# A change to a kernel

A Trainium2 kernel in Tile. Each change is traced through the code before it is run; then its result is given, and at the end why.

## The inputs

From the reference program:

~~~python
D_MODEL = 1024
BATCH = 1
SEQ = 128
DEPTH = 2
DEC_BATCH = 1
DEC_SEQ = 256
PAST_LEN = 128
GRID_W = 64
MIX_WIDTH = D_MODEL
A_WIDTH = MIX_WIDTH // 2
A_HEADS = 4
A_V_DIM = A_WIDTH // A_HEADS
A_QK_DIM = A_V_DIM // 2
B_WIDTH = MIX_WIDTH // 4
C_WIDTH = MIX_WIDTH - A_WIDTH - B_WIDTH
C_GROUPS = 4
C_GROUP_DIM = C_WIDTH // C_GROUPS
CHUNK = 128
CONV_W = 3
D_FF = 4 * D_MODEL
Q_BLOCK = 128
ROPE_BASE = 10000.0
ROPE_AXIS_DIM = A_QK_DIM // 2
IN_WIDTH = 3 * A_WIDTH + 3 * B_WIDTH + 2 * C_WIDTH
EPS = 1e-6
kernel_name = 'hybrid_diffattn_conv_chunkmlp_prefix_dit'
_drawn_inputs = setup_inputs
def setup_inputs(seed: int = 0) -> dict:
    key = jax.random.key(seed)
    ks = jax.random.split(key, 24)
    n = lambda k, s, sc: jax.random.normal(k, s, jnp.float32) * sc
    return {
        'x_prompt': n(ks[0], (BATCH, SEQ, D_MODEL), 1.0),
        'x_sample': n(ks[1], (DEC_BATCH, DEC_SEQ, D_MODEL), 1.0),
        'cache_k': n(ks[2], (DEC_BATCH, DEPTH, PAST_LEN, A_HEADS, 2 * A_QK_DIM), 1.0),
        'cache_v': n(ks[3], (DEC_BATCH, DEPTH, PAST_LEN, A_HEADS, A_V_DIM), 1.0),
        'c': n(ks[4], (DEC_BATCH, D_MODEL), 1.0),
        'c_ctx': n(ks[5], (D_MODEL,), 1.0),
        'w_mod': n(ks[6], (DEPTH, D_MODEL, 6 * D_MODEL), 0.5 * D_MODEL ** -0.5),
        'b_mod': n(ks[7], (DEPTH, 6 * D_MODEL), 0.02),
        'norm_mix': 1.0 + n(ks[8], (DEPTH, D_MODEL), 0.02),
        'norm_mlp': 1.0 + n(ks[9], (DEPTH, D_MODEL), 0.02),
        'w_in': n(ks[10], (DEPTH, D_MODEL, IN_WIDTH), D_MODEL ** -0.5),
        'lam_q1': n(ks[11], (DEPTH, A_QK_DIM), 0.1),
        'lam_k1': n(ks[12], (DEPTH, A_QK_DIM), 0.1),
        'lam_q2': n(ks[13], (DEPTH, A_QK_DIM), 0.1),
        'lam_k2': n(ks[14], (DEPTH, A_QK_DIM), 0.1),
        'subln': 1.0 + n(ks[15], (DEPTH, A_V_DIM), 0.02),
        'conv_w': n(ks[16], (DEPTH, CONV_W, B_WIDTH), CONV_W ** -0.5),
        'conv_b': n(ks[17], (DEPTH, B_WIDTH), 0.02),
        'w_s': n(ks[18], (DEPTH, C_GROUPS, CHUNK, CHUNK), CHUNK ** -0.5),
        'b_s': 1.0 + n(ks[19], (DEPTH, C_GROUPS, CHUNK), 0.02),
        'w_out': n(ks[20], (DEPTH, MIX_WIDTH, D_MODEL), MIX_WIDTH ** -0.5),
        'w_up': n(ks[21], (DEPTH, D_MODEL, D_FF), D_MODEL ** -0.5),
        'w_down': n(ks[22], (DEPTH, D_FF, D_MODEL), D_FF ** -0.5),
        'norm_final': 1.0 + n(ks[23], (D_MODEL,), 0.02),
    }
def setup_inputs(seed=0):
    import zlib
    import numpy as np
    out = dict(_drawn_inputs(seed))
    spreads = {}
    factors = {'norm_mix': 2.843,
     'norm_mlp': 4.576,
     'lam_q1': 6.32,
     'lam_k1': 6.1,
     'lam_q2': 7.442,
     'lam_k2': 8.0,
     'subln': 64.0,
     'conv_b': 24.869,
     'b_s': 25.344,
     'norm_final': 8.447,
     'cache_k': 8.0,
     'cache_v': 8.0}
    for name, (base, spread) in spreads.items():
        noise = np.random.default_rng([zlib.crc32(name.encode()), seed]).standard_normal(out[name].shape)
        drawn = base * np.exp(spread * noise) if base else spread * noise
        out[name] = __import__('jax').numpy.asarray(drawn.astype(out[name].dtype))
    for name, factor in factors.items():
        out[name] = (out[name] * factor).astype(out[name].dtype)
    return out
~~~

## The kernel

This version passes the check below. Lines that stand in the diff are not repeated here, as marked.

~~~python
import math
from contextlib import ExitStack
import concourse.bass as bass
import concourse.tile as tile
from concourse import mybir
from concourse._compat import with_exitstack
F32 = mybir.dt.float32
F32R = mybir.dt.float32r
AF = mybir.ActivationFunctionType
ALU = mybir.AluOpType
AX = mybir.AxisListType
P = 128
DM = 1024
KT = DM // P
DEPTH = 2
TP = 128
TS = 256
T = TP + TS
NH = 4
GRID_W = 64
EPS = 1e-6
FT = 4 * DM // P
HALF = FT // 2
GROUPS = ((0, 0, TP), (1, TP, T))
S_BMOD, S_NMIX, S_NMLP, S_SUBLN, S_CW, S_CB = 0, 48, 56, 64, 65, 71
# ... lines 26 to 38 stand in the diff
    work = ctx.enter_context(tc.tile_pool(name="work", bufs=2))
    ps = ctx.enter_context(tc.tile_pool(name="ps", bufs=1, space=bass.MemoryType.PSUM))
# ... lines 41 to 55 stand in the diff
    sct = const.tile([P, KT, 32], F32, name="sct")
    nc.vector.memset(sct, 0.0)
    se = const.tile([P, KT, 2], F32, name="se")
    nc.scalar.activation(se, c_sb, AF.Exp, scale=-1.0)
    nc.vector.tensor_scalar_add(se, se, 1.0)
    nc.vector.reciprocal(se, se)
    nc.vector.tensor_mul(sct[:, :, 0:2], c_sb, se)
    state = {"chunk": 0}
    def raw_chunk(src):
# ... lines 65 to 77 stand in the diff
        return ps.tile([P, 512], F32, tag="acc", name=name, bufs=4)
    def misc_tile(name="misc"):
        return ps.tile([P, 512], F32, tag="misc", name=name, bufs=3)
    def mm3(out, w, a, wsl, asl, first, last):
        (wh, wl), (ah, al) = w, a
        mm(out, wh[wsl], ah[asl], start=first, stop=False)
        mm(out, wh[wsl], al[asl], start=False, stop=False)
        mm(out, wl[wsl], ah[asl], start=False, stop=last)
# ... lines 86 to 132 stand in the diff
        elif dt == 1:
            stat["acc"] = work.tile([P, T], F32, name="sacc", bufs=1)
# ... lines 135 to 152 stand in the diff
        return y
# ... lines 154 to 160 stand in the diff
            )
        for g, a, b in GROUPS:
            nc.scalar.activation(hh[:, dt, a:b], t[:, a:b], AF.Identity, bias=shift[:, dt, g : g + 1])
        for g, a, b in GROUPS:
            nc.vector.scalar_tensor_tensor(
                hl[:, dt, a:b], t[:, a:b], shift[:, dt, g : g + 1], hh[:, dt, a:b].bitcast(F32),
                ALU.add, ALU.subtract,
            )
    def scaled(dt, scale):
        for g, a, b in GROUPS:
            nc.scalar.activation(hh[:, dt, a:b], x[:, dt, a:b], AF.Identity, scale=scale[:, dt, g : g + 1])
        for g, a, b in GROUPS:
            nc.vector.scalar_tensor_tensor(
                hl[:, dt, a:b], x[:, dt, a:b], scale[:, dt, g : g + 1], hh[:, dt, a:b].bitcast(F32),
                ALU.mult, ALU.subtract,
            )
    def shift_columns(shift):
        nc.scalar.copy(hh[:, :, T:TE], shift)
        nc.vector.tensor_sub(hl[:, :, T:TE], shift, hh[:, :, T:TE].bitcast(F32))
    def residual(dt, pacc, gate):
        for g, a, b in GROUPS:
# ... lines 182 to 200 stand in the diff
                for tt in range(T // P):
                    ah = a[0][:, kt, tt * P : tt * P + P]
                    al = a[1][:, kt, tt * P : tt * P + P]
                    o = out[tt][:, 0:width]
                    mm(o, ah, wh[:, cols], start=(kt == 0), stop=False)
                    mm(o, ah, wl[:, cols], start=False, stop=False)
                    mm(o, al, wh[:, cols], start=False, stop=(kt == KT - 1))
        return out
    zp = [const.tile([P, T + 3], F32, name=f"zp{i}") for i in range(2)]
# ... lines 210 to 221 stand in the diff
        nc.vector.reduce_sum(s2, pr, axis=AX.X)
        nc.scalar.activation(s2, s2, AF.Exp)
        nc.vector.tensor_sub(neg_lam[:, d : d + 1], s2[:, 1:2], s2[:, 0:1])
# ... lines 225 to 301 stand in the diff
                )
            nc.vector.reciprocal(s, s)
            nc.vector.tensor_scalar_mul(s[:, 1:2], s[:, 1:2], neg_lam[:, d : d + 1])
            nc.vector.tensor_scalar_mul(e[:, 1, 0:nk], e[:, 1, 0:nk], s[:, 1:2])
            nc.vector.scalar_tensor_tensor(e[:, 0, 0:nk], e[:, 0, 0:nk], s[:, 0:1], e[:, 1, 0:nk], ALU.mult, ALU.add)
            return e
        at_tiles = {}
        def transpose_unit(h, u, e):
            nk = TP if u == 0 else T
            pt = misc_tile("pt")
            for j in range(nk // P):
                nc.tensor.transpose(pt[:, j * P : j * P + P], e[:, 0, j * P : j * P + P], ident)
            if u == 0:
                at_tiles[h] = (
                    work.tile([P, P], F32, name="atp"),
                    work.tile([P, 3, TS], F32, name="ats"),
                )
                nc.scalar.copy(at_tiles[h][0], pt[:, 0:P])
            else:
                nc.scalar.copy(
                    at_tiles[h][1][:, :, (u - 1) * P : u * P], pt[:, 0:T].rearrange("p (j q) -> p j q", j=3)
                )
        def attend_out(h):
            atp, ats = at_tiles[h]
            cols = slice(h * P, h * P + P)
            po = misc_tile("po")
            mm(po[:, 0:TP], v_t[:, 0, cols], atp, start=True, stop=True)
            for j, vv in enumerate((cv_t[:, cols], v_t[:, 1, cols], v_t[:, 2, cols])):
                mm(po[:, TP:T], vv, ats[:, j, :], start=(j == 0), stop=(j == 2))
# ... lines 331 to 344 stand in the diff
            for u in range(3):
                e = attend_unit(h, u)
                transpose_unit(h, u, e)
            attend_out(h)
        def conv(ct):
# ... lines 350 to 355 stand in the diff
                nc.vector.tensor_mul(z[:, s0 + off : s1 + off], px[:, s0:s1], gc[:, s0:s1])
            w = lambda i: sm[:, lay + S_CW + 2 * i + ct : lay + S_CW + 2 * i + ct + 1]
            b = sm[:, lay + S_CB + ct : lay + S_CB + ct + 1]
            cz = work.tile([P, T + 1], F32, name="cz", tag="tB", bufs=2)
# ... lines 360 to 378 stand in the diff
                g = 2 * ct + g2
# ... lines 380 to 418 stand in the diff
            scaled(dt, amlp[d])
            stat_tile(dt)
        order = (4, 5, 0, 1, 2, 6, 7, 3)
        for i0 in range(0, KT, 2):
            wts = [chunk() for _ in range(2)]
# ... lines 424 to 430 stand in the diff
        rstd = None
        for f in range(2):
            ah = wpool.tile([P, HALF, T], F32R, tag="hidH", name="ah")
            al = wpool.tile([P, HALF, T], F32R, tag="hidL", name="al")
# ... lines 435 to 453 stand in the diff
                pt = acc_tile("pdn")
                for c in range(2):
                    w = chunk()
                    for k in range(8):
# ... lines 458 to 475 stand in the diff
    return np.ascontiguousarray(w[:, cols : cols + P].reshape(KT, P, P).transpose(1, 0, 2)).reshape(P, 1024)
def _pack(inp):
    import numpy as np
    A = {k: np.asarray(v) for k, v in inp.items()}
# ... lines 480 to 493 stand in the diff
                chunks.append(_tiles(w, base + ct * P))
        wv = w[:, VS0 : VS0 + 256].reshape(2, 4, P, 256).transpose(0, 2, 1, 3)
        chunks += list(wv.reshape(2, P, 1024))
        for ct in range(2):
            chunks.append(_tiles(w, U0 + ct * P))
        for i in range(KT):
            chunks.append(_tiles(A["w_out"][d], i * P))
        for f in range(2):
            for i in range(HALF):
                chunks.append(_tiles(A["w_up"][d], (f * HALF + i) * P))
            for dt in range(KT):
                for c in range(2):
# ... lines 506 to 532 stand in the diff
                    (tok % GRID_W).astype(np.float32)[None] * inv[:, None]])
    cos, sin = np.cos(ang), np.sin(ang)
    cs = np.stack([cos, cos], 1).reshape(64, TS)
    sn = np.stack([-sin, sin], 1).reshape(64, TS)
    out["rope"] = np.stack([np.tile(cs, (2, 1)), np.tile(sn, (2, 1))], 1).astype(np.float32)
    out["ident"] = np.eye(P, dtype=np.float32)
    return {k: np.ascontiguousarray(v) for k, v in out.items()}
def kernel(**inputs):
    import numpy as np
    import concourse.bacc as bacc
    from concourse.bass_utils import run_bass_kernel_spmd
    packed = _pack(inputs)
    nc = bacc.Bacc("TRN2", target_bir_lowering=False, num_devices=1)
    arrays, args = {}, []
    for name, a in packed.items():
        arrays[f"in_{name}_dram"] = a
        args.append(nc.dram_tensor(f"in_{name}_dram", a.shape, mybir.dt.from_np(a.dtype), kind="ExternalInput").ap())
    for i, (shape, dtype) in enumerate(_OUTS):
        args.append(nc.dram_tensor(f"out_{i}_dram", shape, mybir.dt.from_np(np.dtype(dtype)), kind="ExternalOutput").ap())
    with tile.TileContext(nc) as tc:
        dit_kernel(tc, *args)
    r = run_bass_kernel_spmd(nc, [arrays], core_ids=[0]).results[0]
    y = r["out_0_dram"].reshape(DM, T).T
    y_prompt = np.ascontiguousarray(y[:TP])[None]
    y_sample = np.ascontiguousarray(y[TP:])[None]
    new_k = np.ascontiguousarray(r["out_1_dram"].transpose(0, 3, 1, 2))[None]
    new_v = r["out_2_dram"].reshape(1, DEPTH, TP, NH, P)
    return y_prompt, y_sample, new_k, new_v
~~~

## The check

Each version is built for the chip and then run in the instruction-level simulator with its race detector on. The run must end, and the outputs must be finite and agree with the reference within bounds. A version can fail by a data race, a semaphore race, a deadlock, NaN or inf, wrong values, a read of memory that it has not written, or a refusal by the build. The simulator fills memory that was never written with NaN and refuses most reads of bytes that still belong to an earlier tile. Tile gives a tile its slot at its first write; tiles of one tag take their slots in the order in which the code first writes them, while other ready work may be reordered; a deadlock over slots is found when the kernel is built.

## Change 1, to the kernel above

~~~diff
--- before.py
+++ after.py
@@ -26,13 +26,10 @@
 S_LAYER = 73
 S_FINAL = DEPTH * S_LAYER
 S_ALL = S_FINAL + KT
-B_LAM, B_BS = 0, 256
-B_LAYER = 512
-B_ALL = DEPTH * B_LAYER
 Q0, K0, V0, GB0, GC0, XI0, U0, VS0 = 0, 512, 1024, 1536, 1792, 2048, 2304, 2560
 TE = T + 2
 @with_exitstack
-def dit_kernel(ctx, tc, xT, cT, wmod, wall, ck, cv, ws, small, big, rope, ident_in, yT, kT_out, v_out):
+def dit_kernel(ctx, tc, xT, cT, wmod, wmodT, wall, ck, cv, ws, lam, bs_in, small, rope, ident_in, yT, kT_out, v_out):
     nc = tc.nc
     const = ctx.enter_context(tc.tile_pool(name="const", bufs=1))
     wpool = ctx.enter_context(tc.tile_pool(name="wpool", bufs=1))
@@ -41,15 +38,15 @@
     mm = nc.tensor.matmul
     c_sb = const.tile([P, KT, 2], F32, name="c_sb")
     nc.sync.dma_start(c_sb, cT)
+    ident = const.tile([P, P], F32, name="ident")
+    nc.scalar.dma_start(ident, ident_in)
     x = const.tile([P, KT, T], F32, name="x")
     sm = const.tile([P, S_ALL], F32, name="sm")
-    bg = const.tile([P, B_ALL], F32, name="bg")
+    nc.scalar.dma_start(sm, small)
+    bs = const.tile([P, DEPTH, 2, P], F32, name="bs")
     rp = const.tile([P, 2, TS], F32, name="rp")
-    ident = const.tile([P, P], F32, name="ident")
     ones_d = const.tile([P, P], F32, name="ones_d")
     nc.vector.memset(ones_d, 1.0 / DM)
-    ones_h = const.tile([P, P], F32, name="ones_h")
-    nc.vector.memset(ones_h, 1.0 / P)
     eps_t = const.tile([P, 1], F32, name="eps_t")
     nc.vector.memset(eps_t, EPS)
     nc.scalar.preload_act_table_set("natural_log_exp_and_others")
@@ -65,13 +62,16 @@
         r = wpool.tile([P, 1024], F32, tag="raw", name="raw", bufs=6)
         nc.sync.dma_start(r, src)
         return r
-    def chunk():
+    def chunk(r=None):
         i = state["chunk"]
         state["chunk"] = i + 1
-        r = raw_chunk(wall[i])
-        hi = wpool.tile([P, 1024], F32R, tag="whi", name="whi", bufs=5)
+        if r is None:
+            r = raw_chunk(wall[i])
+        else:
+            nc.sync.dma_start(r, wall[i])
+        hi = wpool.tile([P, 1024], F32R, tag="whi", name="whi", bufs=4)
         nc.scalar.copy(hi, r)
-        lo = wpool.tile([P, 1024], F32R, tag="wlo", name="wlo", bufs=5)
+        lo = wpool.tile([P, 1024], F32R, tag="wlo", name="wlo", bufs=4)
         nc.vector.tensor_sub(lo, r, hi.bitcast(F32))
         return hi, lo
     def acc_tile(name="acc"):
@@ -86,47 +86,70 @@
     modv = [const.tile([P, 6, KT, 2], F32, name=f"modv{d}") for d in range(DEPTH)]
     amix = [const.tile([P, KT, 2], F32, name=f"amix{d}") for d in range(DEPTH)]
     amlp = [const.tile([P, KT, 2], F32, name=f"amlp{d}") for d in range(DEPTH)]
-    def mod_steps():
-        for d in range(DEPTH):
-            for pr in range(3):
-                pm = ps.tile([P, 512], F32, tag="mod", name="pm", bufs=1)
-                for kt in range(KT):
-                    w = [raw_chunk(wmod[d, pr, kt, i]) for i in range(2)]
-                    for j in range(4):
-                        mm(
-                            pm[32 * j : 32 * j + 32, :],
-                            sct[:, kt, :],
-                            w[j // 2][:, 512 * (j % 2) : 512 * (j % 2) + 512],
-                            start=(kt == 0),
-                            stop=(kt == KT - 1),
-                        )
-                    if kt < KT - 1:
-                        yield
-                tr = work.tile([P, 2 * KT, 32], F32, name="tr", bufs=1)
-                nc.vector.transpose(tr.rearrange("p a b -> p (a b)"), pm)
-                mv = modv[d][:, 2 * pr : 2 * pr + 2].rearrange("p a b g -> p (a b) g")
-                base = d * S_LAYER + S_BMOD + pr * 2 * KT
-                nc.vector.tensor_add(
-                    mv, tr[:, :, 0:2], sm[:, base : base + 2 * KT].unsqueeze(2).to_broadcast([P, 2 * KT, 2])
-                )
-                if pr != 1:
-                    o = d * S_LAYER + (S_NMIX if pr == 0 else S_NMLP)
+    def mod_done(d, v, base):
+        o = d * S_LAYER + S_BMOD + v * KT
+        nc.vector.tensor_add(modv[d][:, v], base, sm[:, o : o + KT].unsqueeze(2).to_broadcast([P, KT, 2]))
+        if v in (1, 4):
+            o = d * S_LAYER + (S_NMIX if v == 1 else S_NMLP)
+            nc.vector.scalar_tensor_tensor(
+                (amix if v == 1 else amlp)[d],
+                modv[d][:, v],
+                1.0,
+                sm[:, o : o + KT].unsqueeze(2).to_broadcast([P, KT, 2]),
+                ALU.add,
+                ALU.mult,
+            )
+    def mod_products():
+        for i, (d, v) in enumerate(MOD_PE):
+            pm = ps.tile([P, 256], F32, tag="mod", name="pm", bufs=1)
+            for kt in range(KT):
+                w = raw_chunk(wmod[i, kt])
+                for j in range(4):
+                    mm(
+                        pm[32 * j : 32 * j + 32, :],
+                        sct[:, kt, :],
+                        w[:, 256 * j : 256 * j + 256],
+                        start=(kt == 0),
+                        stop=(kt == KT - 1),
+                    )
+                if kt < KT - 1:
+                    yield
+            tr = work.tile([P, KT, 32], F32, name="tr", tag="rtmp", bufs=1)
+            nc.vector.transpose(tr.rearrange("p a b -> p (a b)"), pm)
+            mod_done(d, v, tr[:, :, 0:2])
+            yield
+    cb = const.tile([P, 2, DM], F32, name="cb")
+    def spread_silu():
+        for g in range(2):
+            for half in range(2):
+                dg = work.tile([P, 4, P], F32, name="dg", tag="e")
+                for i in range(4):
+                    nc.vector.tensor_scalar_mul(dg[:, i], ident, sct[:, 4 * half + i, g : g + 1])
+                pb = acc_tile("pb")
+                mm(pb, ones_d, dg.rearrange("p a b -> p (a b)"), start=True, stop=True)
+                nc.scalar.mul(cb[:, g, 512 * half : 512 * half + 512], pb, float(DM))
+    def mod_sums():
+        for i, (d, v) in enumerate(MOD_DVE):
+            mr = work.tile([P, KT, 2], F32, name="mr", bufs=2)
+            for dt in range(KT):
+                w = raw_chunk(wmodT[i, dt])
+                for g in range(2):
+                    junk = work.tile([P, DM], mybir.dt.bfloat16, name="junk", tag="rope", bufs=1)
                     nc.vector.scalar_tensor_tensor(
-                        (amix if pr == 0 else amlp)[d],
-                        modv[d][:, 1 if pr == 0 else 4],
-                        1.0,
-                        sm[:, o : o + KT].unsqueeze(2).to_broadcast([P, KT, 2]),
-                        ALU.add,
-                        ALU.mult,
+                        junk, w, 1.0, cb[:, g], ALU.mult, ALU.mult, accum_out=mr[:, dt, g : g + 1]
                     )
-                yield
-    mods = mod_steps()
-    def advance(n):
+                if dt < KT - 1:
+                    yield
+            mod_done(d, v, mr)
+            yield
+    products = mod_products()
+    sums = mod_sums()
+    def advance(steps, n=1):
         for _ in range(n):
-            next(mods, None)
+            next(steps, None)
     stat = {}
-    def stat_tile(dt):
-        sq = work.tile([P, T], F32, name="sq", tag="tA", bufs=5)
+    def stat_tile(dt, end=False):
+        sq = work.tile([P, T], F32, name="sq", tag="tA", bufs=4)
         nc.scalar.activation(sq, x[:, dt, :], AF.Square)
         if dt == 0:
             stat["sq0"] = sq
@@ -135,18 +158,21 @@
             nc.vector.scalar_tensor_tensor(stat["acc"], stat["sq0"], 8.0 * EPS, sq, ALU.add, ALU.add)
         elif dt < KT - 1:
             nc.gpsimd.tensor_add(stat["acc"], stat["acc"], sq)
+        elif end:
+            stat["last"] = sq
         else:
-            stat["last"] = sq
+            nc.vector.tensor_add(stat["acc"], stat["acc"], sq)
     def rsqrt_refined(y, a, ms):
         nc.vector.tensor_mul(a, y, y)
         nc.vector.scalar_tensor_tensor(a, a, -0.5, ms, ALU.mult, ALU.mult)
         nc.vector.scalar_tensor_tensor(y, a, 1.5, y, ALU.add, ALU.mult)
-    def rstd_of_x():
+    def rstd_of_x(end=False):
         pm = misc_tile("pstat")
-        mm(pm[:, 0:T], ones_d, stat["acc"], start=True, stop=False)
-        mm(pm[:, 0:T], ones_d, stat["last"], start=False, stop=True)
+        mm(pm[:, 0:T], ones_d, stat["acc"], start=True, stop=not end)
+        if end:
+            mm(pm[:, 0:T], ones_d, stat["last"], start=False, stop=True)
         y = work.tile([P, T], F32, name="rstd", bufs=1)
-        a = work.tile([P, T], F32, name="rtmp", bufs=1)
+        a = work.tile([P, T], F32, name="rtmp", tag="rtmp", bufs=1)
         nc.scalar.activation(y, pm[:, 0:T], AF.Ln)
         nc.scalar.activation(y, y, AF.Exp, scale=-0.5)
         rsqrt_refined(y, a, pm[:, 0:T])
@@ -154,7 +180,7 @@
     hh = const.tile([P, KT, TE], F32R, name="hh")
     hl = const.tile([P, KT, TE], F32R, name="hl")
     def normed(dt, rstd, scale, shift):
-        t = work.tile([P, T], F32, name="t", tag="tA", bufs=5)
+        t = work.tile([P, T], F32, name="t", tag="tA", bufs=4)
         for g, a, b in GROUPS:
             nc.vector.scalar_tensor_tensor(
                 t[:, a:b], x[:, dt, a:b], scale[:, dt, g : g + 1], rstd[:, a:b], ALU.mult, ALU.mult
@@ -182,19 +208,19 @@
             nc.vector.scalar_tensor_tensor(
                 x[:, dt, a:b], pacc[:, a:b], gate[:, dt, g : g + 1], x[:, dt, a:b], ALU.mult, ALU.add
             )
-    def proj_tiles(a, n=1, cols=T, name="acc"):
-        w = [chunk() for _ in range(n)]
+    def proj_tiles(a, n=1, cols=T, name="acc", w=None):
+        w = w or [chunk() for _ in range(n)]
         pt = [acc_tile(name) for _ in range(n)]
         for kt in range(KT):
             for i in range(n):
                 mm3(pt[i][:, 0:cols], w[i], a, (slice(None), slice(kt * P, kt * P + P)),
                     (slice(None), kt, slice(0, cols)), kt == 0, kt == KT - 1)
         return pt
-    def proj_tokens(a, width):
+    def proj_tokens(a, width, ws=()):
         out = [acc_tile("nat") for _ in range(T // P)]
         per = 1024 // width
         for c in range(KT // per):
-            wh, wl = chunk()
+            wh, wl = ws[c] if c < len(ws) else chunk()
             for i in range(per):
                 kt = c * per + i
                 cols = slice(i * width, i * width + width)
@@ -210,12 +236,13 @@
     for z in zp:
         nc.gpsimd.memset(z, 0.0)
     ZSEG = ((0, TP, 1), (TP, T, 2))
+    KSEG = ((0, 0, TP, 0), (1, TP, T, 2 * TP))
     neg_lam = const.tile([P, DEPTH], F32, name="neg_lam")
     subg = const.tile([P, DEPTH], F32, name="subg")
     def lambdas(d):
         li = 0.8 - 0.6 * math.exp(-0.3 * d)
-        o = d * B_LAYER + B_LAM
-        lv = bg[:, o : o + 256].rearrange("p (a b) -> p a b", b=64)
+        lv = work.tile([P, 4, 64], F32, name="lv", tag="e")
+        nc.sync.dma_start(lv, lam[d])
         pr = work.tile([P, 2, 64], F32, name="lpr", bufs=1)
         nc.vector.tensor_mul(pr, lv[:, 0::2, :], lv[:, 1::2, :])
         s2 = work.tile([P, 2], F32, name="ls", bufs=1)
@@ -225,77 +252,115 @@
         nc.vector.tensor_scalar_add(neg_lam[:, d : d + 1], neg_lam[:, d : d + 1], -li)
         s = d * S_LAYER + S_SUBLN
         nc.vector.tensor_scalar_mul(subg[:, d : d + 1], sm[:, s : s + 1], 1.0 - li)
-    advance(4)
-    nc.sync.dma_start(x, xT)
-    nc.sync.dma_start(sm, small)
-    for dt in range(KT):
-        stat_tile(dt)
-    rstd = rstd_of_x()
-    advance(4)
+    def shift_products(raws, shift):
+        sh = const.tile([P, KT, 32], F32, name="sh")
+        nc.vector.memset(sh, 0.0)
+        nc.vector.tensor_copy(sh[:, :, 0:2], shift)
+        sel = const.tile([P, 2], F32, name="sel")
+        nc.vector.reduce_sum(sel, ident.rearrange("p (j g) -> p g j", j=4)[:, 0:2], axis=AX.X)
+        pb = misc_tile("psh")
+        for r in range(2):
+            for j in range(4):
+                kt = 4 * r + j
+                mm(pb[32 * j : 32 * j + 32, :], sh[:, kt, :], raws[:, :, kt * P : kt * P + P], start=(r == 0), stop=(r == 1))
+        sb = work.tile([P, 512], F32, name="shb", tag="e")
+        nc.scalar.copy(sb, pb)
+        po = misc_tile("psb")
+        for i in range(4):
+            mm(po[:, 2 * i : 2 * i + 2], sb[:, i * P : i * P + P], sel, start=True, stop=True)
+        return po
     for d in range(DEPTH):
         lay = d * S_LAYER
         a = (hh, hl)
-        y = wpool.tile([P, 2, KT, T], F32R, tag="hidH", name="y")
-        yh, yl = y[:, 0], y[:, 1]
-        qkv = wpool.tile([P, HALF * T], F32, tag="hidL", name="qkv")
-        q_t = qkv[:, 0:1536].rearrange("p (h t) -> p h t", h=NH)
-        k_t = qkv[:, 1536:3584].rearrange("p (h t) -> p h t", h=NH)
-        v_t = qkv[:, 3584:5120].rearrange("p (n c) -> p n c", n=3)
-        cv_t = qkv[:, 5120:5632]
-        wsT = work.tile([P, NH, P], F32, name="wsT", bufs=1)
-        def small_loads():
-            if d == 0:
-                nc.sync.dma_start(rp, rope)
-                nc.sync.dma_start(ident, ident_in)
-                nc.sync.dma_start(bg, big)
-                for i in range(DEPTH):
-                    lambdas(i)
-            nc.sync.dma_start(k_t[:, :, TP : 2 * TP], ck[d])
-            nc.sync.dma_start(cv_t, cv[d])
-            nc.sync.dma_start(wsT, ws[d])
+        if d == 0:
+            raws = wpool.tile([P, 4, 1024], F32, tag="hidH", name="raws")
+            advance(products, KT)
+            w = [chunk(raws[:, i]) for i in range(2)]
+            for dt in range(KT):
+                nc.sync.dma_start(x[:, dt], xT[:, dt])
+            for dt in range(KT):
+                scaled(dt, amix[d])
+            spread_silu()
+            pre = proj_tiles(a, 2, T, "pkq", w)
+            for dt in range(KT):
+                stat_tile(dt)
+            w = [chunk(raws[:, i]) for i in range(2, 4)]
+            pre += proj_tiles(a, 2, T, "pkq", w)
+            rstd = rstd_of_x()
+            advance(products, KT)
+        else:
+            pre = proj_tiles(a, 2, TE, "pkq")
+            rstd = rstd_of_x()
+            pre += proj_tiles(a, 2, TE, "pkq")
+        y = wpool.tile([P, 2, KT, T], F32R, tag="hidH", name="y") if d > 0 else None
+        mix = wpool.tile([P, HALF * T], F32, tag="hidL", name="mix")
+        q_t = mix[:, 0:768].rearrange("p (h t) -> p h t", h=2)
+        k_t = mix[:, 768:1792].rearrange("p (h t) -> p h t", h=2)
+        v_t = mix[:, 1792:3328].rearrange("p (n c) -> p n c", n=3)
+        cv_t = mix[:, 3328:3840]
+        wsT = mix[:, 3840:4352].rearrange("p (g t) -> p g t", g=NH)
+        vsn = mix[:, 4352:5120].rearrange("p (n c) -> p n c", n=3)
         def split_y(i, yf):
-            nc.scalar.copy(yh[:, i], yf)
-            nc.vector.tensor_sub(yl[:, i], yf, yh[:, i].bitcast(F32))
+            nc.scalar.copy(y[:, 0, i], yf)
+            nc.vector.tensor_sub(y[:, 1, i], yf, y[:, 0, i].bitcast(F32))
         def rope_apply(t):
-            sh = work.tile([P, TS], F32, name="rsh")
+            rt = work.tile([P, 2, TS], F32, name="rt", tag="rope", bufs=1)
+            sh, t1 = rt[:, 0], rt[:, 1]
             nc.vector.stream_shuffle(sh, t, [(i + 16) % 32 for i in range(32)])
             nc.gpsimd.tensor_mul(sh, sh, rp[:, 1])
-            t1 = work.tile([P, TS], F32, name="rt1")
             nc.gpsimd.tensor_mul(t1, t, rp[:, 0])
             nc.gpsimd.tensor_add(t, t1, sh)
+        parts = {}
         def finish_qk(h):
-            rope_apply(k_t[:, h, 2 * TP :])
-            nc.sync.dma_start(kT_out[d, h], k_t[:, h, 0:TP])
-            rope_apply(q_t[:, h, TP:T])
-        KSEG = ((0, 0, TP, 0), (1, TP, T, 2 * TP))
+            q, k = q_t[:, h % 2], k_t[:, h % 2]
+            nc.sync.dma_start(k[:, TP : 2 * TP], ck[d, h])
+            nc.sync.dma_start(kT_out[d, h], k[:, 0:TP])
+            rope_apply(k[:, 2 * TP :])
+            rope_apply(q[:, TP:T])
+            qs = work.tile([P, 2, TS], F32R, name="qs")
+            kh = work.tile([P, 2, T], F32R, name="kh")
+            kl = work.tile([P, T], F32R, name="kl")
+            lo, hi = slice(0, 64), slice(64, 128)
+            for c, (own, other) in enumerate(((lo, hi), (hi, lo))):
+                nc.scalar.copy(qs[own, c], q[own, TP:T])
+                nc.scalar.copy(kh[own, c], k[own, TP:])
+                nc.scalar.copy(kh[other, c], k[own, TP:])
+                nc.vector.tensor_sub(qs[other, c], q[own, TP:T], qs[own, c].bitcast(F32))
+                nc.vector.tensor_sub(kl[own], k[own, TP:], kh[own, c].bitcast(F32))
+            parts[h] = qs, kh, kl
+        def qk_evict(h, pk, pq, rstd):
+            for g, s0, s1, off in KSEG:
+                nc.vector.tensor_mul(k_t[:, h % 2, off : off + s1 - s0], pk[:, s0:s1], rstd[:, s0:s1])
+            nc.vector.scalar_tensor_tensor(q_t[:, h % 2], pq[:, 0:T], 0.125, rstd, ALU.mult, ALU.mult)
+        def qk_shift(h, bias):
+            for g, s0, s1, off in KSEG:
+                kk = k_t[:, h % 2, off : off + s1 - s0]
+                nc.scalar.activation(kk, kk, AF.Identity, bias=bias[:, 2 * h, g : g + 1])
+                qq = q_t[:, h % 2, s0:s1]
+                nc.scalar.activation(qq, qq, AF.Identity, bias=bias[:, 2 * h + 1, g : g + 1])
         def qk_proj(h):
             (pk,) = proj_tiles(a, name="pk")
             for g, s0, s1, off in KSEG:
-                nc.scalar.copy(k_t[:, h, off : off + s1 - s0], pk[:, s0:s1])
+                nc.scalar.copy(k_t[:, h % 2, off : off + s1 - s0], pk[:, s0:s1])
+            advance(products, STEP[d])
             (pq,) = proj_tiles(a, name="pq")
-            nc.scalar.mul(q_t[:, h, :], pq[:, 0:T], 0.125)
-            finish_qk(h)
-        def qk_proj_scaled(h, rstd, pk, pq):
-            bias = work.tile([P, 2, 2], F32, name="bias", bufs=1)
-            nc.vector.tensor_copy(bias[:, 0], pk[:, T:TE])
-            nc.vector.tensor_scalar_mul(bias[:, 1], pq[:, T:TE], 0.125)
-            tk = work.tile([P, T], F32, name="tk", tag="tA", bufs=5)
-            nc.vector.tensor_mul(tk, pk[:, 0:T], rstd)
-            tq = work.tile([P, T], F32, name="tq", tag="tA", bufs=5)
-            nc.vector.scalar_tensor_tensor(tq, pq[:, 0:T], 0.125, rstd, ALU.mult, ALU.mult)
-            for g, s0, s1, off in KSEG:
-                nc.scalar.activation(k_t[:, h, off : off + s1 - s0], tk[:, s0:s1], AF.Identity, bias=bias[:, 0, g : g + 1])
-                nc.scalar.activation(q_t[:, h, s0:s1], tq[:, s0:s1], AF.Identity, bias=bias[:, 1, g : g + 1])
+            nc.scalar.mul(q_t[:, h % 2], pq[:, 0:T], 0.125)
             finish_qk(h)
         def attend_unit(h, u):
-            nk, k0 = (TP, 0) if u == 0 else (T, TP)
+            nk = TP if u == 0 else T
             nm = work.tile([P, 2], F32, name="nm")
-            e = work.tile([P, 2, T], F32, name="e")
+            e = work.tile([P, 2, T], F32, name="e", tag="e")
             s = work.tile([P, 2], F32, name="s")
+            qs, kh, kl = parts[h]
             for c in range(2):
                 sc = misc_tile("sc")
                 r = slice(64 * c, 64 * c + 64)
-                mm(sc[:, 0:nk], q_t[r, h, u * P : u * P + P], k_t[r, h, k0 : k0 + nk], start=True, stop=True)
+                if u == 0:
+                    mm(sc[:, 0:TP], q_t[r, h % 2, 0:TP], k_t[r, h % 2, 0:TP], start=True, stop=True)
+                else:
+                    cols = slice((u - 1) * P, u * P)
+                    mm(sc[:, 0:T], qs[:, c, cols], kh[:, c], start=True, stop=False)
+                    mm(sc[:, 0:T], qs[r, c, cols], kl[r], start=False, stop=True)
                 nc.vector.tensor_reduce(nm[:, c : c + 1], sc[:, 0:nk], AX.X, ALU.max, negate=True)
                 nc.scalar.activation(
                     e[:, c, 0:nk], sc[:, 0:nk], AF.Exp, bias=nm[:, c : c + 1], accum_out=s[:, c : c + 1]
@@ -331,14 +396,14 @@
             sq = work.tile([P, T], F32, name="osq", bufs=1)
             nc.scalar.activation(sq, po[:, 0:T], AF.Square)
             pm = misc_tile("pms")
-            mm(pm[:, 0:T], ones_h, sq, start=True, stop=True)
+            mm(pm[:, 0:T], ones_d, sq, start=True, stop=True)
             ms = work.tile([P, T], F32, name="oms", bufs=1)
-            nc.scalar.activation(ms, pm[:, 0:T], AF.Identity, bias=eps_t)
+            nc.scalar.activation(ms, pm[:, 0:T], AF.Identity, bias=eps_t, scale=float(DM // P))
             r = work.tile([P, T], F32, name="orr", bufs=1)
             nc.scalar.activation(r, ms, AF.Ln)
             nc.scalar.activation(r, r, AF.Exp, scale=-0.5)
             rsqrt_refined(r, sq, ms)
-            yf = work.tile([P, T], F32, name="yf", tag="tA", bufs=5)
+            yf = work.tile([P, T], F32, name="yf", tag="tA", bufs=4)
             nc.vector.scalar_tensor_tensor(yf, po[:, 0:T], subg[:, d : d + 1], r, ALU.mult, ALU.mult)
             split_y(h, yf)
         def attention(h):
@@ -350,6 +415,7 @@
             (pg,) = proj_tiles(a, name="pgc")
             gc = work.tile([P, T], F32, name="gc", tag="tB", bufs=2)
             nc.scalar.copy(gc, pg[:, 0:T])
+            advance(products, STEP[d])
             (px,) = proj_tiles(a, name="pxi")
             z = zp[ct]
             for s0, s1, off in ZSEG:
@@ -360,19 +426,17 @@
             nc.gpsimd.tensor_scalar(cz, z[:, 0 : T + 1], w(0), b, ALU.mult, ALU.add)
             nc.vector.scalar_tensor_tensor(cz, z[:, 1 : T + 2], w(1), cz, ALU.mult, ALU.add)
             nc.vector.scalar_tensor_tensor(cz, z[:, 2 : T + 3], w(2), cz, ALU.mult, ALU.add)
-            advance(STEP[d])
+            advance(products, 2 * STEP[d])
             (pb,) = proj_tiles(a, name="pgb")
-            yf = work.tile([P, T], F32, name="yf", tag="tA", bufs=5)
+            yf = work.tile([P, T], F32, name="yf", tag="tA", bufs=4)
             for s0, s1, off in ZSEG:
                 nc.vector.tensor_mul(yf[:, s0:s1], pb[:, s0:s1], cz[:, s0 + off - 1 : s1 + off - 1])
             split_y(NH + ct, yf)
         def chunk_mlp_tokens():
             nat = proj_tokens(a, 256)
-            vsn = work.tile([P, 3, 256], F32, name="vsn", bufs=1)
             for i, pt in enumerate(nat):
                 nc.scalar.copy(vsn[:, i, :], pt[:, 0:256])
-            return vsn
-        def chunk_mlp(ct, vsn):
+        def chunk_mlp(ct):
             (pu,) = proj_tiles(a, name="pu")
             pm = misc_tile("pmix")
             for g2 in range(2):
@@ -380,39 +444,57 @@
                 for i in range(3):
                     mm(pm[64 * g2 : 64 * g2 + 64, i * P : i * P + P], vsn[:, i, 64 * g : 64 * g + 64], wsT[:, g, :],
                        start=True, stop=True)
-            o = d * B_LAYER + B_BS + ct * P
             mx = work.tile([P, 3, P], F32, name="mx", tag="tB", bufs=2)
             nc.vector.tensor_add(
                 mx, pm[:, 0:T].rearrange("p (a b) -> p a b", a=3),
-                bg[:, o : o + P].unsqueeze(1).to_broadcast([P, 3, P]),
+                bs[:, d, ct].unsqueeze(1).to_broadcast([P, 3, P]),
             )
-            yf = work.tile([P, T], F32, name="yf", tag="tA", bufs=5)
+            yf = work.tile([P, T], F32, name="yf", tag="tA", bufs=4)
             nc.vector.tensor_mul(yf, pu[:, 0:T], mx.rearrange("p a b -> p (a b)"))
             split_y(NH + 2 + ct, yf)
+        bias = work.tile([P, 4, 2], F32, name="bias", bufs=1)
         if d > 0:
-            pk, pq = proj_tiles(a, 2, TE, "pkq")
-            rstd = rstd_of_x()
+            for i in range(4):
+                nc.vector.tensor_copy(bias[:, i], pre[i][:, T:TE])
+        for h in range(2):
+            qk_evict(h, pre[2 * h], pre[2 * h + 1], rstd)
+        if d == 0:
+            psh = shift_products(raws, modv[0][:, 0])
+            nc.vector.tensor_copy(bias, psh[:, 0:8].rearrange("p (i g) -> p i g", g=2))
+            y = wpool.tile([P, 2, KT, T], F32R, tag="hidH", name="y")
+        nc.vector.tensor_scalar_mul(bias[:, 1::2], bias[:, 1::2], 0.125)
         for dt in range(KT):
             normed(dt, rstd, amix[d], modv[d][:, 0])
-        small_loads()
-        if d > 0:
-            qk_proj_scaled(0, rstd, pk, pq)
-        nat = proj_tokens(a, 512)
+        vw = [chunk() for _ in range(2)]
+        if d == 0:
+            nc.sync.dma_start(rp, rope)
+            nc.sync.dma_start(bs, bs_in)
+        nc.sync.dma_start(cv_t, cv[d])
+        nc.sync.dma_start(wsT, ws[d])
+        nat = proj_tokens(a, 512, vw)
         for i, pt in enumerate(nat):
             nc.scalar.copy(v_t[:, i, :], pt)
         nc.sync.dma_start(v_out[d], v_t[:, 0, :])
-        for h in range(NH):
-            if h > 0 or d == 0:
-                qk_proj(h)
+        if d == 0:
+            for i in range(DEPTH):
+                lambdas(i)
+        for h in range(2):
+            qk_shift(h, bias)
+            finish_qk(h)
             attention(h)
-            advance(STEP[d])
+            advance(products, STEP[d])
+        for h in range(2, NH):
+            qk_proj(h)
+            attention(h)
+            advance(products, 2 * STEP[d])
         for ct in range(2):
             conv(ct)
-            advance(STEP[d])
-        vsn = chunk_mlp_tokens()
+            advance(products, 2 * STEP[d])
+        chunk_mlp_tokens()
         for ct in range(2):
-            chunk_mlp(ct, vsn)
-            advance(STEP[d])
+            advance(products, 2 * STEP[d])
+            chunk_mlp(ct)
+        advance(products, 2 * STEP[d])
         shift_columns(modv[d][:, 3])
         def finish_mixer(dt, pt):
             residual(dt, pt, modv[d][:, 2])
@@ -424,7 +506,7 @@
             outs = [acc_tile("po2") for _ in range(2)]
             for n, kt in enumerate(order):
                 for i in range(2):
-                    mm3(outs[i][:, 0:T], wts[i], (yh, yl), (slice(None), slice(kt * P, kt * P + P)),
+                    mm3(outs[i][:, 0:T], wts[i], (y[:, 0], y[:, 1]), (slice(None), slice(kt * P, kt * P + P)),
                         (slice(None), kt, slice(None)), n == 0, n == KT - 1)
             for i in range(2):
                 finish_mixer(i0 + i, outs[i])
@@ -435,19 +517,21 @@
             for i0 in range(0, HALF, 2):
                 n = 2 if i0 == 0 and f == 0 else 1
                 for i1 in range(i0, i0 + 2, n):
-                    pts = proj_tiles((hh, hl), n, TE, "pup")
+                    pts = proj_tiles(a, n, TE, "pup")
                     if rstd is None:
                         rstd = rstd_of_x()
                     for i, pt in enumerate(pts, i1):
-                        r = work.tile([P, T], F32, name="relu", tag="tA", bufs=5)
-                        bias = work.tile([P, 2], F32, name="ubias")
-                        nc.vector.tensor_copy(bias, pt[:, T:TE])
+                        r = work.tile([P, T], F32, name="relu", tag="tA", bufs=4)
+                        ub = work.tile([P, 2], F32, name="ub")
+                        nc.vector.tensor_copy(ub, pt[:, T:TE])
                         nc.vector.tensor_mul(r, pt[:, 0:T], rstd)
                         for g, s0, s1 in GROUPS:
-                            nc.scalar.activation(r[:, s0:s1], r[:, s0:s1], AF.Relu, bias=bias[:, g : g + 1])
-                        nc.scalar.activation(ah[:, i], r, AF.Square)
-                        nc.vector.tensor_mul(r, r, r)
+                            nc.scalar.activation(r[:, s0:s1], r[:, s0:s1], AF.Relu, bias=ub[:, g : g + 1])
+                        nc.scalar.activation(r, r, AF.Square)
+                        nc.scalar.copy(ah[:, i], r)
                         nc.vector.tensor_sub(al[:, i], r, ah[:, i].bitcast(F32))
+                if i0 % 4 >= UP_SKIP[2 * d + f]:
+                    advance(sums)
             if f == 1 and d + 1 < DEPTH:
                 shift_columns(modv[d + 1][:, 0])
             for dt in range(KT):
@@ -458,18 +542,26 @@
                         kt = c * 8 + k
                         mm3(pt[:, 0:T], w, (ah, al), (slice(None), slice(k * P, k * P + P)),
                             (slice(None), kt, slice(None)), kt == 0, kt == HALF - 1)
+                    if d == 0:
+                        advance(sums)
                 residual(dt, pt, modv[d][:, 5])
                 if f == 1:
-                    if d + 1 < DEPTH:
+                    last = d + 1 == DEPTH
+                    if not last:
                         scaled(dt, amix[d + 1])
-                    stat_tile(dt)
-                advance(2 if f == 0 else 1)
-    rstd = rstd_of_x()
+                    stat_tile(dt, last)
+                    if last:
+                        g = sm[:, S_FINAL + dt : S_FINAL + dt + 1]
+                        nc.scalar.activation(x[:, dt], x[:, dt], AF.Identity, scale=g)
+    rstd = rstd_of_x(True)
     for dt in range(KT):
-        t = work.tile([P, T], F32, name="t", tag="tA", bufs=5)
-        nc.vector.scalar_tensor_tensor(t, x[:, dt, :], sm[:, S_FINAL + dt : S_FINAL + dt + 1], rstd, ALU.mult, ALU.mult)
-        nc.sync.dma_start(yT[dt], t)
-STEP = (2, 0)
+        eng = nc.gpsimd if dt in (2, 5, 7) else nc.vector
+        eng.tensor_mul(x[:, dt], x[:, dt], rstd)
+        nc.sync.dma_start(yT[dt], x[:, dt])
+STEP = (1, 0)
+UP_SKIP = (0, 2, 0, 0)
+MOD_PE = ((0, 1), (0, 0), (0, 2), (0, 3), (0, 4))
+MOD_DVE = ((0, 5), (1, 1), (1, 0), (1, 2), (1, 3), (1, 4), (1, 5))
 _OUTS = [((KT, P, T), "float32"), ((DEPTH, NH, P, TP), "float32"), ((DEPTH, TP, 512), "float32")]
 def _tiles(w, cols):
     import numpy as np
@@ -480,14 +572,16 @@
     xt = np.concatenate([A["x_prompt"][0], A["x_sample"][0]], 0).T
     out = {"xT": xt.reshape(KT, P, T).transpose(1, 0, 2)}
     out["cT"] = np.stack([A["c_ctx"], A["c"][0]], 1).reshape(KT, P, 2).transpose(1, 0, 2)
-    wm = A["w_mod"].reshape(DEPTH, KT, P, 3, 2 * KT, 2, 2, 32)
-    out["wmod"] = wm.transpose(0, 3, 1, 5, 2, 6, 4, 7).reshape(DEPTH, 3, KT, 2, P, 1024)
+    wm = A["w_mod"].reshape(DEPTH, KT, P, 6, KT, 4, 32)
+    out["wmod"] = np.stack([wm[d, :, :, v].transpose(0, 1, 3, 2, 4) for d, v in MOD_PE]).reshape(-1, KT, P, 1024)
+    wm = A["w_mod"].reshape(DEPTH, DM, 6, KT, P)
+    out["wmodT"] = np.stack([wm[d, :, v].transpose(1, 2, 0) for d, v in MOD_DVE])
     chunks = []
     for d in range(DEPTH):
         w = A["w_in"][d]
         kq = [_tiles(w, base + h * P) for h in range(NH) for base in (K0, Q0)]
         wv = w[:, V0 : V0 + 512].reshape(4, 2, P, 512).transpose(0, 2, 1, 3)
-        ahead = 0 if d == 0 else 2
+        ahead = 4
         chunks += kq[:ahead] + list(wv.reshape(4, P, 1024)) + kq[ahead:]
         for ct in range(2):
             for base in (GC0, XI0, GB0):
@@ -506,27 +600,24 @@
                     r0 = f * 2048 + c * 1024
                     chunks.append(_tiles(A["w_down"][d][r0 : r0 + 1024], dt * P))
     out["wall"] = np.stack(chunks)
-    out["ck"] = A["cache_k"][0].transpose(0, 3, 2, 1)
+    out["ck"] = A["cache_k"][0].transpose(0, 2, 3, 1)
     out["cv"] = A["cache_v"][0].reshape(DEPTH, P, 512)
     out["ws"] = A["w_s"].transpose(0, 3, 1, 2)
     small = np.zeros((P, S_ALL), np.float32)
-    big = np.zeros((P, B_ALL), np.float32)
+    lam = np.stack([A[n] for n in ("lam_q1", "lam_k1", "lam_q2", "lam_k2")], 1)
+    out["lam"] = np.broadcast_to(lam[:, None], (DEPTH, P, 4, 64))
+    out["bs"] = np.repeat(A["b_s"].reshape(DEPTH, 2, 2, P), 64, 2).transpose(2, 0, 1, 3)
     col = lambda v: v.reshape(-1, P).T
     for d in range(DEPTH):
-        o, p = d * S_LAYER, d * B_LAYER
+        o = d * S_LAYER
         small[:, o + S_BMOD : o + S_BMOD + 48] = col(A["b_mod"][d])
         small[:, o + S_NMIX : o + S_NMIX + 8] = col(A["norm_mix"][d])
         small[:, o + S_NMLP : o + S_NMLP + 8] = col(A["norm_mlp"][d])
         small[:, o + S_SUBLN] = A["subln"][d]
         small[:, o + S_CW : o + S_CW + 6] = col(A["conv_w"][d])
         small[:, o + S_CB : o + S_CB + 2] = col(A["conv_b"][d])
-        for i, n in enumerate(("lam_q1", "lam_k1", "lam_q2", "lam_k2")):
-            big[:, p + B_LAM + 64 * i : p + B_LAM + 64 * i + 64] = A[n][d][None]
-        for ct in range(2):
-            big[:, p + B_BS + ct * P : p + B_BS + ct * P + P] = np.repeat(A["b_s"][d][2 * ct : 2 * ct + 2], 64, 0)
     small[:, S_FINAL:] = col(A["norm_final"])
     out["small"] = small
-    out["big"] = big
     inv = (10000.0 ** (-np.arange(0, 32, 2, dtype=np.float32) / np.float32(32))).astype(np.float32)
     tok = np.arange(TS)
     ang = np.stack([(tok // GRID_W).astype(np.float32)[None] * inv[:, None],
~~~

### Trace

1. The diff, in order.
   - The arguments, `ident`, `sm` and `bs` loads change; `bg` and `ones_h` go.
   - `chunk` may load into a given `r`; `whi`/`wlo` go from 5 bufs to 4.
   - `mod_steps` splits into `mod_products` (TensorE, tag `mod`) and `mod_sums` (VectorE, over `wmodT` and `cb`). `advance` takes a generator.
   - `spread_silu` fills `cb`. `stat_tile` and `rstd_of_x` gain `end`.
   - `shift_products` computes layer 0's q/k shifts from `raws` (tag `hidH`).
   - `q_t`, `k_t` hold two heads; `wsT`, `vsn` move into `mix` (tag `hidL`). Scores use `qs`, `kh`, `kl`.
   - The mixer gets new `advance(products, ...)` calls; up and down projections get `advance(sums)`.
   - The tail scales `x` in place. `STEP`, `UP_SKIP`, `MOD_PE`, `MOD_DVE` and the packing are new.

2. Layer 0 start: is `amix[0]` written before `scaled(dt, amix[d])`? `mod_products` yields after kt 0 to 6 and once after `mod_done`, so one vector takes 8 steps. `advance(products, KT)` is 8 steps and finishes (0,1), which writes `amix[0]`. The second set of 8 finishes (0,0), before `shift_products` and `normed` read `modv[0][:, 0]`. Both reads have a writer.

3. Do the TensorE weights match their sum? `wmod` packs p, then j (4), then kt (8), then 32 columns, so `w[:, 256*j : 256*j+256]` is j's 8 blocks of 32. Outputs start at 32j, and the 32-by-32 VectorE transpose of `[P, 256]` gives `tr[32j+c, b, g]`, feature 128b + 32j + c. `tr[:, :, 0:2]` is `[P, 8, 2]`, matching `modv[d][:, v]`.

4. `spread_silu`: `dg[:, i]` is the identity scaled by `sct` per partition. `ones_d` (1/1024) times it puts `sct[m]`/1024 in column m of every partition, and the copy multiplies by 1024. So `cb[:, g, 512*half:...]` is silu(c) in feature order. `wmodT[i, dt]` is `[P, DM]` with the output feature on the partition, so the accumulated product is the required dot product. `junk` is bf16 but `accum_out` lands in the F32 `mr`.

5. `shift_products`: chunks 0 to 3 are K0, Q0, K1, Q1 by `ahead = 4`, and land in `raws[:, 0..3]`. Rows 32j+g of `pb` collect kt = j and 4+j, `sel` sums the four j, and `po[:, 2i:2i+2]` is chunk i's shift for both groups. Each 32-row group starts once at r=0 and adds at r=1. The Trainium skill's PSUM page clears written bits by bank and 32-partition quadrant, and each j has its own quadrant, so the four open groups do not clear each other. The new `y` under `hidH` is first written after this use of `raws`.

6. PSUM: `acc` 4, `misc` 3, `mod` 1 make 8 banks. `pre` holds four `acc` tiles, freed by `qk_evict` before `proj_tokens` asks for three. The `pb` tiles of `spread_silu` are copied out first. For d > 0 the fifth user is also the token projection, after the evictions. No slot cycle appears.

7. Scores: for c=0, `qs` holds the rounded q in partitions 0-63 and its remainder in 64-127; `kh[:, 0]` holds the rounded k in both halves. The full product gives (qh + ql)kh, and `kl[r]` adds qh·kl. For c=1 the halves swap, and `kh[own, 1]` is written before `kl[own]` reads it. Every byte is filled.

8. Do the products reach (0,2), (0,3), (0,4) in time? They need 24 further steps. Heads 0 and 1 give 2. Heads 2 and 3 give 1+2 each, 6. Two convs give 1+2+2 each, 10. The chunk part gives 2+2 and a closing 2, 6. The sum is 24, so `shift_columns(modv[0][:, 3])`, `modv[0][:, 2]` and `amlp[0]` are all written just in time.

9. Now the sums. Do they keep the same pace? `mod_sums` also takes 8 steps per vector: dt 0 to 6 yield, and dt 7 runs `mod_done` and yields. Required ends: (0,5) at 8, (1,1) at 16, (1,0) at 24, (1,2) at 32, (1,3) at 40, (1,4) at 48, (1,5) at 56.
   - d=0, f=0, up: `i0` = 0, 2, ..., 14, `UP_SKIP[0]` = 0, so 8 steps. `modv[0][:, 5]` is ready for the first down residual.
   - d=0, f=0, down: `advance(sums)` stands inside `for c`, so 8 × 2 = 16; total 24. (1,1) and (1,0) are done.
   - d=0, f=1, up: `UP_SKIP[1]` = 2; `i0 % 4 >= 2` holds for 2, 6, 10, 14 only, so 4; total 28.
   - d=0, f=1, down: 16; total 44.

10. Layer 1 starts at 44. `modv[1][:, 3]` (40) and `modv[1][:, 2]` (32) exist. Is `amlp[1]` there? It is written only by `mod_done(1, 4, mr)`, in step 48. At 44 only dt 0 to 3 of (1,4) have been summed.

11. Could a call inside layer 1's mixer supply the missing four? Every mixer call names `products`, with `STEP[1]` = 0, and that generator has neither (1,4) nor a write to `amlp[1]`. The output-projection loop is covered by kept lines and the diff, and holds no advance: `finish_mixer` calls `residual`, then `scaled(dt, amlp[d])`, then `stat_tile`. An old `advance(n)` left in a hidden line would call `next` on an integer. So the first `scaled(0, amlp[1])` is issued with `amlp[1]` never written.

12. Would scheduling hide this? Dependencies follow code order, and the write comes later, at the fourth `advance(sums)` of layer 1's first up pass. The ScalarE activation with `scale=amlp[1][:, 0, 0:1]` has no earlier writer to wait for. `amlp[1]` is a tile of its own in `const`, so no earlier value stands in it. The next gate is short too: layer 1's first up pass brings the total to 52, while `modv[1][:, 5]` needs 56 before the first down residual.

13. Remaining places. The tail multiplies `x` on GpSimd or VectorE from SBUF operands, which is legal. `stat_tile` squares `x` before the final in-place scale, in code order. `bias[:, 1::2]` is scaled by 0.125 after both fills. These show no fault.

14. Ranking: the read of `amlp[1]` four steps before its writer is fixed by constants and occurs on every schedule. Its effect would be NaN, but the read of unwritten memory comes first. The forecast is a read of memory that was never written, in layer 1's `finish_mixer`.

Verdict before the run: it reads memory that it has not written, or goes out of bounds (chance of passing: 4 in 100).

### Result

The version read memory that it had not written, or went out of bounds.

~~~text
RuntimeError: Attempt to read data for sbuf tensor amlp1_93 (id: 21) accessed memory that's uninitialized
~~~

## Trying a fix

Steps 9 to 11 found this fault: `amlp1_93` is `amlp[1]`, read at 44 steps of `sums` but written in the 48th. `UP_SKIP[1]` = 2 drops four calls. Restoring them also lifts step 12's total for `modv[1][:, 5]` from 52 to 56.

~~~diff
--- before.py
+++ after.py
@@ -560,5 +560,5 @@
         nc.sync.dma_start(yT[dt], x[:, dt])
 STEP = (1, 0)
-UP_SKIP = (0, 2, 0, 0)
+UP_SKIP = (0, 0, 0, 0)
 MOD_PE = ((0, 1), (0, 0), (0, 2), (0, 3), (0, 4))
 MOD_DVE = ((0, 5), (1, 1), (1, 0), (1, 2), (1, 3), (1, 4), (1, 5))
~~~

Layer 0 now takes 8 + 16 + 8 + 16 = 48 steps, which finishes `amlp[1]` before layer 1 reads it. Layer 1's first up pass brings 56 and finishes `modv[1][:, 5]` before the first down residual. The four moved steps use the same `raw`, `rope` and `mr` tags with the same tile sizes and bufs, so space is unchanged. The remaining risk is a later fault, in the values or a race, that the early stop hid. Chance of passing: 90 in 100.

The patched version passed the check.

The run confirms that layer 0's 48 steps finish `amlp[1]` before layer 1 reads it, and that no later fault stops the check; it says nothing of a chip, where the patched version was not run. The patch cures the fault and adds no ordering beyond the missing write. It gives up the skip in layer 0's second up pass. Four further `advance(sums)` calls after layer 0's last down projection would supply the same count.

## Why change 1 failed

The rule comes from the message and from code order: an operand needs an earlier writer. Before the change one generator, `mod_steps`, took 48 steps for all of `modv`, `amix` and `amlp`. The printed calls supplied 4 + 4, then 10 × 2 in layer 0's mixer (four heads, two calls for each of the two convs, and two chunk parts) and 16 + 8 in its down passes. That is 52, four more than needed, so every vector was finished before layer 1 began.

On a chip, the activation would scale by whatever bytes stood there and give wrong values, since nothing makes it wait for a later write (not run).

The trace in hindsight. The forecast was right, and by the real cause. Steps 9 to 11 decided it, and they hold. Step 11's output-projection loop can be read in full from the kept lines and the diff, and holds no advance; the result, and the pass of the patched version with the four missing steps restored, agree with that reading. Step 12 named a second shortage, of `modv[1][:, 5]`; the run stopped earlier, so it was not observed, and the patched version lacks it because its count reaches 56 there. The sound findings on the `products` count of 24, the `shift_products` bits and the PSUM slots fit the passing run, which settles nothing about the chip.

To carry over. When a change splits precomputed values into generators advanced from scattered calls, count the steps supplied before each consumer in every layer, and compare them with the step in which its last writer runs, skip constants included.
